# A change to a kernel

A Trainium2 kernel in Tile for eight cores. Each change is traced through the code before it is run; then its result is given, and at the end why.

## The inputs

From the reference program:

~~~python
D_MODEL = 1024
BATCH = 1
SEQ = 512
DEPTH = 2
N_MEM = 256
RMS_EPS = 1e-6
N_SUBNORMS = 6
ML_HEADS = 4
ML_QK_DIM = D_MODEL // 2 // ML_HEADS
ML_V_DIM = D_MODEL // ML_HEADS
ML_CHUNK = 64
ML_GATE_CAP = 15.0
ML_IN_WIDTH = 2 * ML_HEADS * ML_QK_DIM + 2 * D_MODEL + 2 * ML_HEADS
SB_HEADS = 16
SB_HEAD_DIM = D_MODEL // SB_HEADS
SB_BLOCK = 128
XA_HEADS = 4
XA_HEAD_DIM = D_MODEL // XA_HEADS
D_FF = -(-8 * D_MODEL // (3 * 256)) * 256
N_ML_LAYERS = (DEPTH + 1) // 2
N_SB_LAYERS = DEPTH // 2
kernel_name = "hybrid_mlstm_stickbreak_memxattn_trunk"
_drawn_inputs = setup_float32
def setup_float32(seed: int = 0) -> dict:
    key = jax.random.key(0)
    ks = jax.random.split(key, 16)
    def w(k, shape, fan_in):
        return jax.random.normal(k, shape, jnp.float32) * (fan_in ** -0.5)
    x = jax.random.normal(ks[0], (BATCH, SEQ, D_MODEL), jnp.float32)
    mem = jax.random.normal(ks[1], (BATCH, N_MEM, D_MODEL), jnp.float32)
    mem_norm_gain = 1.0 + 0.02 * jax.random.normal(ks[2], (D_MODEL,), jnp.float32)
    norm_gains = 1.0 + 0.02 * jax.random.normal(ks[3], (DEPTH, N_SUBNORMS, D_MODEL), jnp.float32)
    ml_w_in = w(ks[4], (N_ML_LAYERS, D_MODEL, ML_IN_WIDTH), D_MODEL)
    kb1, kb2 = jax.random.split(ks[5])
    b_in = 0.01 * jax.random.normal(kb1, (N_ML_LAYERS, ML_HEADS), jnp.float32)
    b_f = jnp.linspace(3.0, 6.0, ML_HEADS)[None, :] + 0.01 * jax.random.normal(kb2, (N_ML_LAYERS, ML_HEADS), jnp.float32)
    ml_b_gate = jnp.concatenate([b_in, b_f], axis=-1)
    ml_head_gain = 1.0 + 0.02 * jax.random.normal(ks[6], (N_ML_LAYERS, D_MODEL), jnp.float32)
    ml_w_out = w(ks[7], (N_ML_LAYERS, D_MODEL, D_MODEL), D_MODEL)
    sb_w_qkv = w(ks[8], (N_SB_LAYERS, D_MODEL, 3 * D_MODEL), D_MODEL)
    sb_w_out = w(ks[9], (N_SB_LAYERS, D_MODEL, D_MODEL), D_MODEL)
    xa_w_q = w(ks[10], (DEPTH, D_MODEL, D_MODEL), D_MODEL)
    xa_w_kv = w(ks[11], (DEPTH, D_MODEL, 2 * D_MODEL), D_MODEL)
    xa_w_o = w(ks[12], (DEPTH, D_MODEL, D_MODEL), D_MODEL)
    ffn_w_gate_up = w(ks[13], (DEPTH, D_MODEL, 2 * D_FF), D_MODEL)
    ffn_w_down = w(ks[14], (DEPTH, D_FF, D_MODEL), D_FF)
    return {"x": x, "mem": mem, "mem_norm_gain": mem_norm_gain, "norm_gains": norm_gains,
            "ml_w_in": ml_w_in, "ml_b_gate": ml_b_gate, "ml_head_gain": ml_head_gain, "ml_w_out": ml_w_out,
            "sb_w_qkv": sb_w_qkv, "sb_w_out": sb_w_out,
            "xa_w_q": xa_w_q, "xa_w_kv": xa_w_kv, "xa_w_o": xa_w_o,
            "ffn_w_gate_up": ffn_w_gate_up, "ffn_w_down": ffn_w_down}
def setup_float32(seed=0):
    import zlib
    import numpy as np
    out = dict(_drawn_inputs(seed))
    spreads = {}
    factors = {}
    for name, (base, spread) in spreads.items():
        noise = np.random.default_rng([zlib.crc32(name.encode()), seed]).standard_normal(out[name].shape)
        drawn = base * np.exp(spread * noise) if base else spread * noise
        out[name] = __import__('jax').numpy.asarray(drawn.astype(out[name].dtype))
    for name, factor in factors.items():
        out[name] = (out[name] * factor).astype(out[name].dtype)
    return out
def setup_inputs():
    return {k: jnp.asarray(v).astype(jnp.bfloat16) for k, v in setup_float32(0).items()}
~~~

## The kernel

This version passes the check below. Parts that the changes do not touch are left out, as marked.

~~~python
from concourse import mybir
import concourse.bass as bass
BF = mybir.dt.bfloat16
F32 = mybir.dt.float32
AF = mybir.ActivationFunctionType
ALU = mybir.AluOpType
AX = mybir.AxisListType
G8 = [list(range(8))]
EPS = 1e-6
NEG = -1.0e30
CAP = 5.0e14
LNEXP = "natural_log_exp_and_others"
EXPTANH = "exp_and_others"
H4 = ("core_a", "core_b")
ALL = ("core_a", "core_b", "hbm")
def input_shard_spec():
    return {
        "mem": (None, "hbm", None),
        "xa_w_q": (None, None, H4),
        "xa_w_o": (None, H4, None),
        "ffn_w_down": (None, ALL, None),
        "ml_head_gain": (None, ALL),
    }
def kernel(tc, ins, outs):
    nc = tc.nc
    with (
        tc.sbuf_pool(name="const", bufs=1) as cp,
        tc.sbuf_pool(name="wt", bufs=1) as wp,
        tc.sbuf_pool(name="act", bufs=1) as ap,
        tc.psum_pool(name="ps", bufs=8) as pp,
    ):
        with tc.manual_schedule():
            body(tc, nc, ins, outs, cp, wp, ap, pp)
def body(tc, nc, ins, outs, cp, wp, ap, pp):
    uid = [0]
    gate = [None]
    def load(out, in_):
        d = nc.sync.dma_start(out=out, in_=in_)
        if gate[0] is not None:
            tc.add_manual_dep(
                d.ins,
                gate[0].ins.name,
                mybir.DependencyInfo(mybir.DependencyClass.Sync, mybir.DependencyReason.DATA),
                reason="load after",
            )
            gate[0] = None
        return d
    def ps(shape, dt=F32):
        uid[0] += 1
        return pp.tile(shape, dt, name=f"ps{uid[0]}", tag="ps")
    def sb(shape, dt=BF, name="t", tag=None, bufs=None, pool=None):
        uid[0] += 1
        kw = {}
        if tag is not None:
            kw["tag"] = tag
        if bufs is not None:
            kw["bufs"] = bufs
        return (pool or ap).tile(shape, dt, name=f"{name}{uid[0]}", **kw)
    V, S, T, G = nc.vector, nc.scalar, nc.tensor, nc.gpsimd
# ... lines 60 to 68 left out
    vh = vpid // 2
    def run(*gens):
        for g in gens:
            for _ in g:
                pass
    def kview(a):
        return a.rearrange("(k p) n -> p k n", p=128)
# ... lines 76 to 91 left out
    def load_xa(l):
        w = sb([128, 8, 768], BF, "wxa", pool=wp, tag="A", bufs=1)
        load(out=w[:, :, 0:256], in_=kview(ins["xa_w_kv"][l][:, bass.ds(hid * 256, 256)]))
        load(out=w[:, :, 256:512], in_=kview(ins["xa_w_q"][l]))
        load(out=w[:, :, 512:768], in_=kview(ins["xa_w_kv"][l][:, bass.ds(hid * 256 + 1024, 256)]))
        wo = sb([128, 2, 1024], BF, "wxo", pool=wp, tag="wxo", bufs=2)
        load(out=wo[:], in_=ins["xa_w_o"][l].rearrange("(d p) n -> p d n", p=128))
        wxa.append((w, wo))
    def load_out(name):
        w = sb([128, 8, 1024], BF, "wout", pool=wp, tag="wout", bufs=1)
        yield w
        for q in range(4):
            load(out=w[:, 2 * q : 2 * q + 2, :], in_=kview(ins[name][0])[:, 2 * q : 2 * q + 2, :])
            yield
    ffw = []
    def load_gu(l):
        wgu = sb([128, 8, 704], BF, "wgu", pool=wp, tag="wgu", bufs=1)
        g = ins["ffn_w_gate_up"][l]
        ffw.append([wgu, None])
        for kk in range(2):
            for c in range(2):
                load(
                    out=wgu[:, 4 * kk : 4 * kk + 4, 352 * c : 352 * c + 352],
                    in_=kview(g[512 * kk : 512 * kk + 512, bass.ds(pid * 352 + 2816 * c, 352)]),
                )
                yield
    def load_dn(l):
        wdn = sb([128, 3, 1024], BF, "wdn", pool=wp, tag="wdn", bufs=1)
        d = ins["ffn_w_down"][l]
        load(out=wdn[:, 0:2, :], in_=kview(d[0:256, :]))
        load(out=wdn[0:96, 2, :], in_=d[256:352, :])
        ffw[l][1] = wdn
# ... lines 124 to 129 left out
    gu0 = load_gu(0)
    next(gu0)
    next(gu0)
    def load_sb():
        wsb = sb([128, 8, 384], BF, "wsb", pool=wp, tag="win")
        for j in range(3):
            load(out=wsb[:, :, 128 * j : 128 * j + 128], in_=kview(ins["sb_w_qkv"][0][:, bass.ds(pid * 128 + 1024 * j, 128)]))
        return wsb
    def tri(dt, cmp, base, pat, cm, fill, init, name):
        t = sb([128, 128], dt, name, pool=cp)
        G.memset(t[:], init)
        G.affine_select(out=t[:], in_=t[:], compare_op=cmp, fill=fill, base=base, pattern=[[pat, 128]], channel_multiplier=cm)
        return t
    def const(shape, dt, v, name):
        t = sb(shape, dt, name, pool=cp)
        V.memset(t[:], v)
        return t
# ... lines 147 to 170 left out
    o1024 = const([128, 128], BF, 1.0 / 1024, "o1024")
    ones = const([128, 128], BF, 1.0, "ones")
    o256 = const([128, 128], BF, 1.0 / 256, "o256")
    nones = const([128, 128], BF, -1.0, "nones")
    def act(out, in_, f, scale=1.0, bias=None, accum=None):
        kw = {}
        if accum is not None:
            kw["accum_out"] = accum
        return S.activation(out, in_, f, bias=(zc[: in_.shape[0], :] if bias is None else bias), scale=scale, **kw)
    def rstd_of(out, ss, scale):
        tmp = sb(list(out.shape), F32, "lnv", tag=f"lnv{'_'.join(map(str, out.shape))}", bufs=2)
        act(tmp[:], ss, AF.Ln, scale=scale, bias=epsc[: out.shape[0], :])
        act(out, tmp[:], AF.Exp, scale=-0.5)
    mm = T.matmul
    def warm(n):
        if n <= 0:
            return
        p = ps([128, 512])
        for _ in range(n):
            mm(p[:], lhsT=ident[:], rhs=ident[:].unsqueeze(1).broadcast_to([128, 4, 128]), start=True, stop=True)
    def s8(t):
        return t.rearrange("p (s f) -> p s f", s=8)
    def fl(t):
        return t.rearrange("p a b c -> p a (b c)")
    def coll(*dsts):
        return tc.collective(replica_groups=G8, shared_outs=list(dsts), sems=len(dsts))
    def a2a(cc, i, dst, src):
        inc = cc.remote_dma_broadcast_einops(dst, src, remote_sem=cc.sems[i], rearrange="R p S f -> S p R f")
        cc.wait_inc(cc.sems[i], inc, acquire=[dst])
    def ag(cc, i, dst, src):
        inc = cc.remote_dma_broadcast_einops(dst, src, remote_sem=cc.sems[i], repeat="R p f -> S p R f")
        cc.wait_inc(cc.sems[i], inc, acquire=[dst])
    warm(4)
    ssx = sb([128, 4], F32, "ssx")
# ... lines 205 to 209 left out
    GT = sb([128, 96], F32, "GT", pool=cp)
    V.tensor_copy(GT[:], gps[:])
    G2 = sb([128, 9], F32, "G2", pool=cp)
    def gain(l, i):
        return GT[:, (l * 6 + i) * 8 : (l * 6 + i) * 8 + 8]
    def gb(l, i, n, k0=0, nk=8):
        return gain(l, i)[:, k0 : k0 + nk].unsqueeze(2).broadcast_to([128, nk, n])
    for i in range(4):
# ... lines 218 to 235 left out
    for i in range(4):
# ... lines 237 to 240 left out
        V.scalar_tensor_tensor(gall[:, i, 0:1], vp[:, bass.ds(vh + 128, 1)], rs, bsel[:, 0:1], ALU.mult, ALU.add)
        V.scalar_tensor_tensor(gall[:, i, 1:2], vp[:, bass.ds(vh + 132, 1)], rs, bsel[:, 1:2], ALU.mult, ALU.add)
        S.mul(Vt[:, i, :], vp[:, 0:128], rs)
    qT = sb([128, 512], BF, "qT", tag="c512", bufs=4)
    kT = sb([128, 512], BF, "kT", tag="c512", bufs=4)
    og = sb([128, 512], BF, "og", tag="c512", bufs=4)
    def proj(c0):
        p = ps([128, 512])
        for k in range(8):
            mm(p[:], lhsT=wml[:, k, c0 : c0 + 128], rhs=hT[:, k, :], start=(k == 0), stop=(k == 7))
        return p
    memT = sb([128, 8, 128], BF, "memT", pool=cp)
    def mem_T(hf):
        tp = ps([128, 4, 128], BF)
        for k in range(4):
            T.transpose(tp[:, k, :], memn[:, 512 * hf + 128 * k : 512 * hf + 128 * k + 128], ident[:])
        V.tensor_tensor(
            memT[:, 4 * hf : 4 * hf + 4, :], tp[:], G2[:, 4 * hf : 4 * hf + 4].unsqueeze(2).broadcast_to([128, 4, 128]), ALU.mult
        )
    AB = {}
    def xa_kv(l, c0):
        w = wxa[l][0]
        t = sb([128, 2, 128], BF, "kvT", tag="kvT", bufs=2)
        p = ps([128, 2, 128])
        for d in range(2):
            for k in range(8):
                mm(p[:, d, :], lhsT=w[:, k, c0 + 128 * d : c0 + 128 * d + 128], rhs=memT[:, k, :], start=(k == 0), stop=(k == 7))
        return p, t
    def xa_A(l):
        w = wxa[l][0]
        kp, KT = xa_kv(l, 0)
        tps = []
        for d in range(2):
            tp = ps([128, 1024], BF)
            for k in range(8):
                T.transpose(tp[:, 128 * k : 128 * k + 128], w[:, k, 256 + 128 * d : 384 + 128 * d], ident[:])
            tps.append(tp)
        yield
        wqT = sb([128, 2, 1024], BF, "wqT", tag="wqT", bufs=1)
        V.tensor_scalar(KT[:], kp[:], 1.0 / 16, None, ALU.mult)
        for d in range(2):
            V.tensor_copy(wqT[:, d, 0:512], tps[d][:, 0:512])
            S.copy(wqT[:, d, 512:1024], tps[d][:, 512:1024])
        yield
        Aloc = sb([128, 8, 128], BF, "Aloc", tag="Aloc", bufs=1)
        AB["A", l] = Aloc
        pa = []
        for hf in range(2):
            p = ps([128, 4, 128])
            for k in range(4):
                for d in range(2):
                    mm(p[:, k, :], lhsT=wqT[:, d, 512 * hf + 128 * k : 512 * hf + 128 * k + 128], rhs=KT[:, d, :], start=(d == 0), stop=(d == 1))
            pa.append(p)
        yield
        for hf in range(2):
            if hf:
                yield
            V.tensor_tensor(
                Aloc[:, 4 * hf : 4 * hf + 4, :], pa[hf][:], gain(l, 2)[:, 4 * hf : 4 * hf + 4].unsqueeze(2).broadcast_to([128, 4, 128]), ALU.mult
            )
        yield
    def xa_B(l):
        wo = wxa[l][1]
        vp, VT = xa_kv(l, 512)
        yield
        V.tensor_copy(VT[:], vp[:])
        yield
        Bloc = sb([128, 1024], BF, "Bloc", tag="Bloc", bufs=1)
        AB["B", l] = Bloc
        pb = []
        for hf in range(2):
            p = ps([128, 512])
            for d in range(2):
                mm(p[:], lhsT=VT[:, d, :], rhs=wo[:, d, 512 * hf : 512 * hf + 512], start=(d == 0), stop=(d == 1))
            pb.append(p)
            yield
        V.tensor_copy(Bloc[:, 0:512], pb[0][:])
        yield
        AB["Bi", l] = S.copy(Bloc[:, 512:1024], pb[1][:])
        yield
    def xa_bufs(l):
        AB["AA", l] = sb([128, 8, 1024], BF, "Aall", pool=wp, tag="Aall", bufs=1)
        AB["BB", l] = sb([128, 8, 1024], BF, "Ball", pool=wp, tag="Ball", bufs=1)
    def send_B(cc, i, l, hf):
        ag(cc, i, AB["BB", l][:, :, 512 * hf : 512 * hf + 512], AB["B", l][:, 512 * hf : 512 * hf + 512])
    def send_A(cc, i, l, hf):
        ag(cc, i, AB["AA", l][:, :, 512 * hf : 512 * hf + 512], AB["A", l][:, 4 * hf : 4 * hf + 4, :].rearrange("p k m -> p (k m)"))
    GGs = {}
    def gg(l, i, l2, i2):
        if (l, i) not in GGs:
            t = sb([128, 8], F32, "gg", pool=cp)
            V.tensor_tensor(t[:], gain(l, i), gain(l2, i2), ALU.mult)
            GGs[l, i] = t
        return GGs[l, i]
    def bc8(t, f0, nf):
        return t[:, f0 : f0 + nf].unsqueeze(2).broadcast_to([128, nf, 64])
    PIECES = ((0, 4), (4, 2), (6, 2))
    class Post:
        def __init__(self, xT, l, i, nxt=None):
            self.xT, self.l, self.i, self.nxt = xT, l, i, nxt
            self.p = ps([128, 64])
            self.yg = sb([128, 8, 64], BF, "yg", tag="yg", bufs=1)
            self.g = gain(l, i)
            self.pend = []
            self.pi = []
            self.n = 0
            if nxt is not None:
                self.G = gg(l, i, *nxt)
                self.xg = sb([128, 8, 64], BF, "xg", tag="xg", bufs=1)
                V.tensor_tensor(self.xg[:], xT[:], gb(*nxt, 64), ALU.mult)
                self.ygg = sb([128, 8, 64], BF, "ygg", tag="ygg", bufs=1)
        def piece(self, y, f0, nf):
            sq = sb([128, nf, 64], BF, "sq", tag=f"sq{nf}", bufs=1 if nf == 4 else 2)
            self.pi.append(act(sq[:], y, AF.Square))
            c = slice(f0, f0 + nf)
            if self.nxt is not None:
                V.tensor_tensor(self.ygg[:, c, :], y, bc8(self.G, f0, nf), ALU.mult)
            V.tensor_tensor(self.yg[:, c, :], y, bc8(self.g, f0, nf), ALU.mult)
            self.pend.append((sq, nf))
        def stats(self):
            for sq, nf in self.pend:
                for k in range(nf):
                    mm(self.p[:], lhsT=o1024[:], rhs=sq[:, k, :], start=(self.n == 0), stop=(self.n == 7))
                    self.n += 1
            self.pend = []
        def end(self, wm=0, parts=((0, 4), (4, 4))):
            if self.nxt is not None:
                parts = HP
            self.stats()
            warm(wm)
            r = sb([128, 64], BF, "rr", tag="rr", bufs=2)
            rstd_of(r[:], self.p[:], 1.0)
            def rb(n):
                return r[:].unsqueeze(1).broadcast_to([128, n, 64])
            self.h = None
            if self.nxt is not None:
                self.h = sb([128, 8, 64], BF, "hl", tag="hl", bufs=1)
                t = sb([128, 8, 64], BF, "tt", tag="tt", bufs=2)
                def tt(f0, nf):
                    V.tensor_tensor(t[:, f0 : f0 + nf, :], self.ygg[:, f0 : f0 + nf, :], rb(nf), ALU.mult)
                tt(*parts[0])
                tt(*parts[1])
                for n, (f0, nf) in enumerate(parts):
                    if n == 2:
                        tt(f0, nf)
                    self.hi = V.tensor_tensor(self.h[:, f0 : f0 + nf, :], self.xg[:, f0 : f0 + nf, :], t[:, f0 : f0 + nf, :], ALU.add)
                parts = ((0, 8),)
            xn = sb([128, 8, 64], BF, "xT", tag="xT", bufs=2)
            t = sb([128, 8, 64], BF, "tt", tag="tt", bufs=2)
            for f0, nf in parts:
                V.tensor_tensor(t[:, f0 : f0 + nf, :], self.yg[:, f0 : f0 + nf, :], rb(nf), ALU.mult)
            for f0, nf in parts:
                V.tensor_tensor(xn[:, f0 : f0 + nf, :], self.xT[:, f0 : f0 + nf, :], t[:, f0 : f0 + nf, :], ALU.add)
            self.x = xn
            return xn
    def gemm64(w, rhs, po):
        for n, (f0, nf) in enumerate(PIECES):
            y = ps([128, nf, 64])
            for f in range(nf):
                F = f0 + f
                for m, r in enumerate((0, 1, 4, 5, 2, 3, 6, 7)):
                    mm(y[:, f, :], lhsT=w[:, r, 128 * F : 128 * F + 128], rhs=rhs(r), start=(m == 0), stop=(m == 7))
            if n:
                po.stats()
            po.piece(y[:], f0, nf)
    HP = ((0, 2), (2, 2), (4, 4))
    def gather(po, l, i, fill=None):
        xT = po.x
        h01 = sb([128, 2, 8, 2, 64], BF, "hg", tag="hg", bufs=2)
        h2 = sb([128, 8, 4, 64], BF, "hg", tag="hg", bufs=2)
        hg = [h01[:, 0], h01[:, 1], h2[:]]
        rg = sb([128, 8, 64], BF, "rg", tag="rg", bufs=1)
        with coll(*[fl(t) for t in hg], rg[:]) as cc:
            for q, (k0, nk) in enumerate(HP):
                ag(cc, q, fl(hg[q]), po.h[:, k0 : k0 + nk, :].rearrange("p k t -> p (k t)"))
            sq = sb([128, 8, 64], BF, "sqx", tag="sqx", bufs=1)
            V.tensor_tensor(sq[:], xT[:], xT[:], ALU.mult)
            p = ps([128, 64])
            for k in range(8):
                mm(p[:], lhsT=o1024[:], rhs=sq[:, k, :], start=(k == 0), stop=(k == 7))
            r = sb([128, 64], BF, "rr", tag="rr", bufs=2)
            rstd_of(r[:], p[:], 1.0)
            ag(cc, 3, rg[:], r[:])
            if fill is not None:
                fill()
        def hk(k):
            q = 0 if k < 2 else 1 if k < 4 else 2
            return hg[q][:, :, k - HP[q][0], :]
        return hk, rg
    def xattn(xT, l):
        A, B = AB["AA", l], AB["BB", l]
        sq = sb([128, 8, 64], BF, "sqx", tag="sqx", bufs=1)
        V.tensor_tensor(sq[:], xT[:], xT[:], ALU.mult)
        sps = []
        for h in range(2):
            sp = ps([128, 256])
            for k in range(8):
                for hf in range(2):
                    mm(
                        sp[64 * hf : 64 * hf + 64, :],
                        lhsT=xT[:, k, :],
                        rhs=A[:, 4 * hf + 2 * h : 4 * hf + 2 * h + 2, 128 * k : 128 * k + 128],
                        start=(k == 0),
                        stop=(k == 7),
                        tile_position=(0, 64 * hf),
                    )
            sps.append(sp)
            if h == 0:
                st = ps([128, 2])
                for hf in range(2):
                    for k in range(8):
                        mm(st[64 * hf : 64 * hf + 64, 0:1], lhsT=sq[:, k, :], rhs=o1024[:, 0:1], start=(k == 0), stop=(k == 7), tile_position=(0, 64 * hf))
                r = sb([128, 1], F32, "xr", tag="xr", bufs=2)
                rstd_of(r[:], st[:, 0:1], 1.0)
        PT = sb([128, 4, 128], BF, "PT", tag="PT", bufs=1)
        Ps, dgs = [], []
        for h in range(2):
            sp = sps[h]
            mx = sb([128, 1], F32, "mx", tag="mx", bufs=2)
            V.tensor_reduce(mx[:], sp[:], AX.X, ALU.max, negate=True)
            V.tensor_scalar(mx[:], mx[:], r[:], None, ALU.mult)
            P = sb([128, 256], BF, "P", tag="P", bufs=2)
            sm = sb([128, 1], F32, "sm", tag="sm", bufs=2)
            act(P[:], sp[:], AF.Exp, scale=r[:], bias=mx[:], accum=sm[:])
            Ps.append((P, sm))
        for h in range(2):
            P, sm = Ps[h]
            rc = sb([128, 1], F32, "rc", tag="rc", bufs=2)
            dg = sb([128, 128], BF, "dg", tag="dg", bufs=2)
            V.reciprocal(rc[:], sm[:])
            V.tensor_scalar(dg[:], ident[:], rc[:], None, ALU.mult)
            dgs.append(dg)
        warm(4)
        tps = []
        for h in range(2):
            tp = ps([128, 2, 128])
            for c in range(2):
                mm(tp[:, c, :], lhsT=Ps[h][0][:, 128 * c : 128 * c + 128], rhs=dgs[h][:], start=True, stop=True)
            if h == 0:
                S.copy(PT[:, 0:2, :], tp[:])
            else:
                V.tensor_copy(PT[:, 2:4, :], tp[:])
        po = Post(xT, l, 3, (l, 4))
        gemm64(B, lambda R: PT[:, R % 4, 64 * (R // 4) : 64 * (R // 4) + 64], po)
        po.end(6)
        return po
    def ffn(po0, l, tail=None, loads=None, nxt=None):
        hk, rg = gather(po0, l, 4)
        po = Post(po0.x, l, 5, nxt)
        S.preload_act_table_set(EXPTANH)
        wgu, wdn = ffw[l]
        aT = sb([128, 3, 512], BF, "aT", tag="aT", bufs=1)
        rgf = rg[:].rearrange("p s t -> p (s t)")
        GU = []
        def gu(i, p, c0, k0, nk=4):
            n = 128 if i < 2 else 96
            for k in range(k0, k0 + nk):
                mm(p[0:n, :], lhsT=wgu[:, k, c0 + 128 * i : c0 + 128 * i + n], rhs=hk(k), start=(k == 0), stop=(k == 7))
        for i in range(3):
            n = 128 if i < 2 else 96
            gp, up = ps([128, 512]), ps([128, 512])
            if i == 0:
                for k0, nk in HP:
                    gu(i, gp, 0, k0, nk)
                    gu(i, up, 352, k0, nk)
            else:
                gu(i, gp, 0, 0)
                gu(i, gp, 0, 4)
                gu(i, up, 352, 0)
                gu(i, up, 352, 4)
            gs = sb([128, 512], BF, "gs", tag="gs", bufs=2)
            gsi = V.tensor_tensor(gs[0:n, :], gp[0:n, :], rgf[0:n, :], ALU.mult)
            if i == 0 and loads is not None:
                loads(gsi)
            th = sb([128, 512], BF, "th", tag="thb", bufs=2)
            act(th[0:n, :], gs[0:n, :], AF.Tanh, scale=0.5)
            g1 = sb([128, 512], BF, "g1", tag="g1", bufs=2)
            V.tensor_tensor(g1[0:n, :], gs[0:n, :], rgf[0:n, :], ALU.mult)
            g2 = sb([128, 512], BF, "g2", tag="g2", bufs=2)
            V.scalar_tensor_tensor(g2[0:n, :], th[0:n, :], 1.0, g1[0:n, :], ALU.add, ALU.mult)
            V.scalar_tensor_tensor(aT[0:n, i, :], up[0:n, :], 0.5, g2[0:n, :], ALU.mult, ALU.mult)
        S.preload_act_table_set(LNEXP)
        PF = ((0, 2), (2, 2), (4, 2), (6, 1), (7, 1))
        rcvs = [sb([128, 8, nf, 64], BF, "frcv", tag=f"frcv{nf}", bufs=nf + 1) for _, nf in PF]
        pd = [ps([128, 512]) for _ in range(3)]
        for F in range(3):
            for i in range(2):
                mm(pd[F][:], lhsT=wdn[:, i, 128 * F : 128 * F + 128], rhs=aT[:, i, :], start=(i == 0), stop=False)
        with coll(*[fl(t[:]) for t in rcvs]) as cc:
            for q, (f0, nf) in enumerate(PF):
                snd = sb([128, 8, nf, 64], BF, "fsnd", tag="fsnd" if q == 2 else f"fsnd{nf}", bufs=1 if q == 2 else 2)
                for f in range(nf):
                    F = f0 + f
                    if F < 3:
                        p = pd[F]
                    else:
                        p = ps([128, 512])
                        for i in range(2):
                            mm(p[:], lhsT=wdn[:, i, 128 * F : 128 * F + 128], rhs=aT[:, i, :], start=(i == 0), stop=False)
                    mm(p[:], lhsT=wdn[0:96, 2, 128 * F : 128 * F + 128], rhs=aT[0:96, 2, :], start=False, stop=True)
                    V.tensor_copy(snd[:, 0:4, f, :], s8(p[:])[:, 0:4, :])
                    S.copy(snd[:, 4:8, f, :], s8(p[:])[:, 4:8, :])
                a2a(cc, q, fl(rcvs[q][:]), fl(snd[:]))
        for q, (f0, nf) in enumerate(PF):
            y = ps([128, nf, 64])
            for R in range(8):
                mm(y[:], lhsT=ident[:], rhs=rcvs[q][:, R, :, :], start=(R == 0), stop=(R == 7))
            po.piece(y[:], f0, nf)
        po.stats()
        if tail is not None:
            tail(po)
        po.end(0, ((0, 2), (2, 2), (4, 2), (6, 2)))
        return po
    def finish(xT):
        fo = sb([64, 4, 8, 256], BF, "fo", pool=wp, tag="wout", bufs=1)
        dst = outs[0][0].rearrange("(r t) d -> t r d", t=64)
        with coll(*[fo[:, q, :, :] for q in range(4)]) as cc:
            for q in range(4):
                fp = ps([64, 256], BF)
                for k in range(2):
                    T.transpose(fp[:, 128 * k : 128 * k + 128], xT[:, 2 * q + k, :], ident[:])
                fin = sb([64, 256], BF, "fin", tag="fin", bufs=4)
                if q % 2 == 0:
                    V.tensor_copy(fin[:], fp[:])
                else:
                    S.copy(fin[:], fp[:])
                ag(cc, q, fo[:, q, :, :], fin[:])
        for q in range(4):
            (sync if q % 2 == 0 else nc.scalar).dma_start(out=dst[:, :, 256 * q : 256 * q + 256], in_=fo[:, q, :, :])
    V.tensor_scalar(gall[:], gall[:], 600.0, None, ALU.min)
    ge = sb([128, 4, 2], F32, "ge")
    act(ge[:], gall[:], AF.Exp, scale=2.0 / 15)
    V.tensor_scalar(ge[:], ge[:], 1.0, None, ALU.add)
    rc = sb([128, 4, 2], F32, "rcg")
    V.reciprocal(rc[:], ge[:])
    ef = sb([128, 4], F32, "ef")
    act(ef[:], rc[:, :, 1], AF.Exp, scale=30.0, bias=n15[:])
    ig = sb([128, 4], F32, "ig")
    V.tensor_scalar(ig[:], rc[:, :, 0], -30.0, 15.0, ALU.mult, ALU.add)
    lfn = sb([128, 4], F32, "lfn")
    act(lfn[:], ef[:], AF.Ln, bias=onec[:])
    rbp = ps([128, 512])
    for i in range(4):
        mm(rbp[:, 128 * i : 128 * i + 128], lhsT=rsb[:, i : i + 1].broadcast_to([128, 128]), rhs=ident[:], start=True, stop=True)
    rb = sb([128, 512], BF, "rb", tag="c512", bufs=4)
    S.copy(rb[:], rbp[:])
    memn = sb([128, 1024], BF, "memn", tag="Bloc", bufs=1)
    ssm = sb([128, 1], F32, "ssm")
    junk = sb([128, 1024], BF, "junk", tag="junk", bufs=1)
    act(junk[:], memt[:], AF.Square, accum=ssm[:])
    rsm = sb([128, 1], F32, "rsm")
    rstd_of(rsm[:], ssm[:], 1.0 / 1024)
    kp = proj(264)
    V.tensor_copy(kT[:], kp[:])
# ... lines 595 to 598 left out
    mm(cf[:, 3:4], lhsT=onesf[:], rhs=lfn[:, 0:1], start=False, stop=True)
    V.tensor_tensor(asw[:, :, 0], ig[:], cf[:], ALU.add)
    V.tensor_copy(asw[:, :, 32], cf[:])
    V.tensor_scalar(memn[:], memt[:], rsm[:], None, ALU.mult)
    qp = ps([128, 512])
    def qproj(a, b):
        for k in range(a, b):
            mm(qp[:], lhsT=wml[:, k, 136:264], rhs=hT[:, k, :], start=(k == 0), stop=(k == 7))
# ... lines 607 to 610 left out
    V.tensor_tensor_scan(Rw[0:1, :], arow[0:1, :], zc[0:1, :].broadcast_to([1, 512]), 0.0, ALU.max, ALU.max)
    S.copy(Rw[32:33, :], arow[32:33, :])
    asb = sb([128, 4], F32, "asb")
    V.scalar_tensor_tensor(asb[:], lnx[:], -0.5, asw[:, :, 0], ALU.mult, ALU.add)
    gps2 = ps([128, 9], BF)
    T.transpose(gps2[:], grow2[:], ident[0:9, 0:9])
# ... lines 617 to 624 left out
    s2 = ps([128, 512])
    for j, (t, o) in enumerate(((s0, 0), (s1, 0), (s2, 0), (s2, 256))):
        w = 512 - 128 * j
        mm(t[:, o : o + w], lhsT=kT[:, 128 * j : 128 * j + 128], rhs=qT[:, 128 * j : 512], start=True, stop=True, skip_group_check=True)
        sps.append(t[:, o : o + w])
    Ds = [sb([128, 512 - 128 * j], BF, "DT", tag=f"w{512 - 128 * j}", bufs=4) for j in range(4)]
    for j in range(3):
        act(Ds[j][:, 128:], Mb[:, 128 * j + 128 : 512], AF.Exp, bias=asb[:, j : j + 1])
    mem_T(0)
    mem_T(1)
# ... lines 635 to 643 left out
    for j in range(4):
        w = 512 - 128 * j
        act(Ds[j][:, 0:128], Mb[:, 128 * j : 128 * j + 128], AF.Exp, bias=asb[:, j : j + 1])
        PTm.append(sb([128, w], BF, "PTm", tag=f"w{w}", bufs=4))
    def ptm(j):
        V.tensor_tensor(PTm[j][:], sps[j], Ds[j][:], ALU.mult)
# ... lines 650 to 655 left out
    ptm(3)
    oe = sb([128, 512], F32, "oe", tag="th", bufs=2)
    act(oe[:], oc[:], AF.Exp, scale=-1.0)
    act(oe[:], oe[:], AF.Ln, bias=onec[:])
    act(og[:], oe[:], AF.Exp, scale=-1.0)
    emb = sb([128, 512], BF, "emb", tag="c512", bufs=4)
    act(emb[:], nmb[:], AF.Exp)
    den = ps([128, 512])
    num = ps([128, 512])
    for t, L in ((den, lambda j: ones[:]), (num, lambda j: Vt[:, j, :])):
        for j in range(4):
            mm(t[:, 128 * j : 512], lhsT=L(j), rhs=PTm[j][:], start=(j == 0), stop=(j == 3))
    dab = sb([128, 512], BF, "dab", tag="c512", bufs=4)
    act(dab[:], den[:], AF.Abs)
    snd = sb([128, 8, 3, 64], BF, "msnd", tag="fsnd", bufs=1)
    V.tensor_copy(snd[:, :, 1, :], s8(num[:]))
    V.scalar_tensor_tensor(snd[:, :, 0, :], s8(num[:]), G2[:, 8:9], s8(og[:]), ALU.mult, ALU.mult)
    snl = V.scalar_tensor_tensor(snd[:, :, 2, :], s8(emb[:]), CAP, s8(dab[:]), ALU.min, ALU.max)
    xa_bufs(0)
    fA, fB = xa_A(0), xa_B(0)
    rcv = sb([128, 8, 3, 64], BF, "mrcv", tag="aT", bufs=1)
    xT = sb([128, 8, 64], BF, "xT", tag="xT", bufs=2)
    with coll(fl(rcv[:]), AB["AA", 0][:, :, 0:512], AB["AA", 0][:, :, 512:1024], AB["BB", 0][:, :, 0:512], AB["BB", 0][:, :, 512:1024]) as cc:
        a2a(cc, 0, fl(rcv[:]), fl(snd[:]))
        next(fA)
        next(fA)
        gate[0] = snl
        next(gu0)
        next(fA)
        zsq = sb([128, 4, 64], BF, "zsq")
        act(zsq[:], rcv[:, 0:8:2, 2, :], AF.Square, scale=EPS ** 0.5)
        usq = sb([128, 8, 64], BF, "usq", tag="sqx", bufs=1)
        V.tensor_tensor(usq[:], rcv[:, :, 1, :], rcv[:, :, 1, :], ALU.mult)
        next(fA)
        send_A(cc, 1, 0, 0)
        hs = ps([128, 4, 64])
        mm(hs[:], lhsT=ident[:], rhs=zsq[:], start=True, stop=False)
        mm(hs[:], lhsT=o256[:], rhs=usq[:, 0:8:2, :], start=False, stop=False)
        mm(hs[:], lhsT=o256[:], rhs=usq[:, 1:8:2, :], start=False, stop=True)
        lnh = sb([128, 4, 64], F32, "lnh")
        act(lnh[:], hs[:], AF.Ln)
        rh = sb([128, 4, 64], BF, "rh")
        act(rh[:], lnh[:], AF.Exp, scale=-0.5)
        next(fA)
        send_A(cc, 2, 0, 1)
        xT0p = ps([128, 512], BF)
        for k in range(8):
            T.transpose(xT0p[:, 64 * k : 64 * k + 64], xo[:, 128 * k : 128 * k + 128], ident[0:64, 0:64])
        next(fB)
        S.copy(xT[:], s8(xT0p[:]))
        hN = sb([128, 8, 64], BF, "hN", tag="hN", bufs=1)
        for e in range(2):
            V.tensor_tensor(hN[:, e:8:2, :], rcv[:, e:8:2, 0, :], rh[:], ALU.mult)
        next(fB)
        po = Post(xT, 0, 1)
        gemm64(wout0, lambda r: hN[:, r, :], po)
        next(fB)
        po.stats()
        next(fB)
        next(fB)
        send_B(cc, 3, 0, 0)
        x = po.end()
        next(fB)
        send_B(cc, 4, 0, 1)
        gate[0] = AB["Bi", 0]
        run(gu0)
    po = xattn(x, 0)
    fA, fB = xa_A(1), xa_B(1)
    def loads0(first):
        gate[0] = first
        w = load_sb()
        load_xa(1)
        late.append(w)
    def loads1(po):
        gate[0] = po.pi[2]
        for _ in range(3):
            next(gu1)
    gu1 = load_gu(1)
    def fill1(po):
        loads1(po)
        next(fA)
    late = []
    wo1 = load_out("sb_w_out")
    wout1 = next(wo1)
    gate[0] = po.pi[0]
    load_dn(0)
    next(wo1)
    next(wo1)
    po = ffn(po, 0, fill1, loads0, (1, 0))
    wsb = late[0]
    hk, rg = gather(po, 1, 0, lambda: next(fA))
    po = Post(po.x, 1, 1)
    xa_bufs(1)
    S.preload_act_table(AF.Softplus)
    rgf = rg[:].rearrange("p s t -> p (s t)")
    qs = sb([128, 512], BF, "qs", tag="c512", bufs=4)
    ks = sb([128, 512], BF, "ks", tag="c512", bufs=4)
    vs = sb([128, 4, 128], BF, "vs")
    qk = [ps([128, 512]), ps([128, 512])]
    for k0, nk in HP:
        for c in range(2):
            for k in range(k0, k0 + nk):
                qk1 = mm(qk[c][:], lhsT=wsb[:, k, 128 * c : 128 * c + 128], rhs=hk(k), start=(k == 0), stop=(k == 7))
        if k0 == 0:
            gate[0] = qk1
            run(wo1)
            run(gu1)
            load_dn(1)
    rcol = ps([128, 4])
    for i in range(4):
        mm(rcol[:, i : i + 1], lhsT=rgf[0:1, 128 * i : 128 * i + 128], rhs=prowb[:, 0:1], start=True, stop=True)
    V.scalar_tensor_tensor(qs[:], qk[0][:], 0.125, rgf, ALU.mult, ALU.mult)
    for e in (256, 0):
        V.tensor_tensor(ks[:, e : e + 256], qk[1][:, e : e + 256], rgf[:, e : e + 256], ALU.mult)
    rcs = sb([128, 4], F32, "rcs")
    V.tensor_copy(rcs[:], rcol[:])
    def vproj(i):
        p = ps([128, 128])
        for k in range(8):
            for e in range(2):
                mm(p[64 * e : 64 * e + 64, :], lhsT=hk(k)[:, 2 * i + e, :], rhs=wsb[:, k, 256:384], start=(k == 0), stop=(k == 7), tile_position=(0, 64 * e))
        V.tensor_scalar(vs[:, i, :], p[:], rcs[:, i : i + 1], None, ALU.mult)
    Zb = {}
# ... lines 779 to 785 left out
    W = (512, 384, 384)
    SP, AT = {}, {}
    def zj(t, j):
        return t[:, 256:384] if j == 3 else t[:, 0 : 512 - 128 * j]
    for h in range(2):
        e = 64 * h
        for b in (2, 1, 0):
            for j in ((0,), (1,), (2, 3))[b]:
                mm(zj(Zb[h, b], j), lhsT=ks[e : e + 64, 128 * j : 128 * j + 128], rhs=qs[e : e + 64, 128 * j : 512], start=False, stop=True, skip_group_check=True)
            s = sb([128, W[b]], BF, "SP", tag=("w512", "w384", "w384b")[b], bufs=4)
            act(s[:], Zb[h, b][:, 0 : W[b]], AF.Softplus)
            SP[h, b] = s
    S.preload_act_table_set(LNEXP)
    def spj(h, j):
        return zj(SP[h, min(j, 2)], j)
    def accum(h):
        for b in (2, 1, 0):
            for j in ((0,), (1,), (3, 2))[b]:
                zz = zj(Zb[h, b], j)
                for i in range(3, j, -1):
                    mm(zz[:, 128 * (i - j) :], lhsT=nones[:], rhs=spj(h, i), start=False, stop=False, skip_group_check=True)
                mm(zz, lhsT=ntri[:], rhs=spj(h, j), start=False, stop=True, skip_group_check=True)
            a = sb([128, W[b]], BF, "AT", tag=("w512", "w384", "w384b")[b], bufs=4)
            act(a[:], Zb[h, b][:, 0 : W[b]], AF.Exp)
            AT[h, b] = a
    next(fA)
    next(fA)
    next(fA)
    vproj(1)
    vproj(2)
    vproj(3)
    accum(0)
    next(fB)
    next(fB)
    accum(1)
    on = ps([128, 512])
# ... lines 822 to 824 left out
    osn = sb([128, 8, 64], BF, "osn")
    osi = V.tensor_copy(osn[:], s8(on[:]))
    orc = sb([128, 8, 64], BF, "orc", tag="hN", bufs=1)
    with coll(AB["AA", 1][:, :, 0:512], AB["AA", 1][:, :, 512:1024], orc[:], AB["BB", 1][:, :, 0:512], AB["BB", 1][:, :, 512:1024]) as cc:
        send_A(cc, 0, 1, 0)
        send_A(cc, 1, 1, 1)
        a2a(cc, 2, orc[:], osn[:])
        next(fB)
        next(fB)
        next(fB)
        send_B(cc, 3, 1, 0)
        next(fB)
        send_B(cc, 4, 1, 1)
    gemm64(wout1, lambda r: orc[:, r, :], po)
    po = xattn(po.end(), 1)
    po = ffn(po, 1)
    xT = po.x
    finish(xT)
~~~

## The check

Each version is built for the chip and then run in the instruction-level simulator with its race detector on. The run must end, and the outputs must be finite and agree with the reference within bounds. A version can fail by a data race, a semaphore race, a deadlock, NaN or inf, wrong values, a read of memory that it has not written, or a refusal by the build. The simulator fills memory that was never written with NaN and refuses most reads of bytes that still belong to an earlier tile. Tile gives a tile its slot at its first write; tiles of one tag take their slots in the order in which the code first writes them, while other ready work may be reordered; a deadlock over slots is found when the kernel is built. The race detector takes semaphore waits and drains, with what follows from them, as order. Queue order serves between TensorE's matmuls and transposes, except in the row-tile case below; on another engine it does not order a compute instruction's write after an earlier compute instruction's read, whatever the distance. It also counts as data races, when nothing orders them, two engines on one PSUM bank and 32-partition quadrant, reads included; two matmuls from different row tiles of one tiling mode into one bank and quadrant; and two Pool instructions in which different Q7 cores both read or both write the same 16 partitions, the cores being counted from each operand's start partition. A wait on an engine's compute instruction covers its earlier compute instructions. Most reads of SBUF or PSUM bytes last written under another tensor's name are refused, padding included.

## Change 1, to the kernel above

~~~diff
--- before.py
+++ after.py
@@ -336,7 +336,8 @@
         return t[:, f0 : f0 + nf].unsqueeze(2).broadcast_to([128, nf, 64])
     PIECES = ((0, 4), (4, 2), (6, 2))
     class Post:
-        def __init__(self, xT, l, i, nxt=None):
+        def __init__(self, xT, l, i, nxt=None, sg=None):
+            self.sg = sg
             self.xT, self.l, self.i, self.nxt = xT, l, i, nxt
             self.p = ps([128, 64])
             self.yg = sb([128, 8, 64], BF, "yg", tag="yg", bufs=1)
@@ -347,7 +348,10 @@
             if nxt is not None:
                 self.G = gg(l, i, *nxt)
                 self.xg = sb([128, 8, 64], BF, "xg", tag="xg", bufs=1)
-                V.tensor_tensor(self.xg[:], xT[:], gb(*nxt, 64), ALU.mult)
+                for k0 in (0, 4):
+                    V.tensor_tensor(self.xg[:, k0 : k0 + 4, :], xT[:, k0 : k0 + 4, :], gb(*nxt, 64, k0, 4), ALU.mult)
+                    if sg is not None and k0 == 0:
+                        ag(sg.cc, 0, fl(sg.xg), flk(self.xg[:, 0:4, :]))
                 self.ygg = sb([128, 8, 64], BF, "ygg", tag="ygg", bufs=1)
         def piece(self, y, f0, nf):
             sq = sb([128, nf, 64], BF, "sq", tag=f"sq{nf}", bufs=1 if nf == 4 else 2)
@@ -355,6 +359,8 @@
             c = slice(f0, f0 + nf)
             if self.nxt is not None:
                 V.tensor_tensor(self.ygg[:, c, :], y, bc8(self.G, f0, nf), ALU.mult)
+                if self.sg is not None and f0 == 0:
+                    ag(self.sg.cc, 1, fl(self.sg.yg), flk(self.ygg[:, 0:4, :]))
             V.tensor_tensor(self.yg[:, c, :], y, bc8(self.g, f0, nf), ALU.mult)
             self.pend.append((sq, nf))
         def stats(self):
@@ -365,11 +371,12 @@
             self.pend = []
         def end(self, wm=0, parts=((0, 4), (4, 4))):
             if self.nxt is not None:
-                parts = HP
+                parts = HP if self.sg is None else HS
             self.stats()
             warm(wm)
             r = sb([128, 64], BF, "rr", tag="rr", bufs=2)
             rstd_of(r[:], self.p[:], 1.0)
+            self.r = r
             def rb(n):
                 return r[:].unsqueeze(1).broadcast_to([128, n, 64])
             self.h = None
@@ -381,7 +388,7 @@
                 tt(*parts[0])
                 tt(*parts[1])
                 for n, (f0, nf) in enumerate(parts):
-                    if n == 2:
+                    if n >= 2:
                         tt(f0, nf)
                     self.hi = V.tensor_tensor(self.h[:, f0 : f0 + nf, :], self.xg[:, f0 : f0 + nf, :], t[:, f0 : f0 + nf, :], ALU.add)
                 parts = ((0, 8),)
@@ -403,12 +410,42 @@
             if n:
                 po.stats()
             po.piece(y[:], f0, nf)
-    HP = ((0, 2), (2, 2), (4, 4))
+    HP = ((0, 1), (1, 1), (2, 2), (4, 4))
+    HS = ((4, 2), (6, 2), (0, 4))
+    def flk(t):
+        return t.rearrange("p k t -> p (k t)")
+    def gview(t, o, nk):
+        return t[:, 512 * o : 512 * (o + nk)].rearrange("p (r k t) -> p r k t", r=8, k=nk)
+    class Split:
+        def __init__(self):
+            a = sb([128, 4096], BF, "hg", tag="hg", bufs=2)
+            b = sb([128, 4096], BF, "hg", tag="hg", bufs=2)
+            self.xg, self.yg = gview(a, 0, 4), gview(a, 4, 4)
+            self.h = [gview(b, 0, 2), gview(b, 2, 2), gview(b, 4, 4)]
+            self.rg = sb([128, 8, 2, 64], BF, "rg", tag="rg", bufs=1)
+            self.cm = coll(fl(self.xg), fl(self.yg), *[fl(t) for t in self.h], fl(self.rg[:]))
+            self.cc = self.cm.__enter__()
+        def hk(self, k):
+            q = 2 if k < 4 else k // 2 - 2
+            return self.h[q][:, :, k - HS[q][0], :]
+        def finish(self, po):
+            for q, (k0, nk) in enumerate(HS):
+                ag(self.cc, 2 + q, fl(self.h[q]), flk(po.h[:, k0 : k0 + nk, :]))
+            sq = sb([128, 8, 64], BF, "sqx", tag="sqx", bufs=1)
+            V.tensor_tensor(sq[:], po.x[:], po.x[:], ALU.mult)
+            p = ps([128, 64])
+            for k in range(8):
+                mm(p[:], lhsT=o1024[:], rhs=sq[:, k, :], start=(k == 0), stop=(k == 7))
+            r = sb([128, 2, 64], BF, "rl", tag="rl", bufs=1)
+            rstd_of(r[:, 0, :], p[:], 1.0)
+            i = V.tensor_tensor(r[:, 1, :], r[:, 0, :], po.r[:], ALU.mult)
+            ag(self.cc, 5, fl(self.rg[:]), flk(r[:]))
+            self.cm.__exit__(None, None, None)
+            return i
     def gather(po, l, i, fill=None):
         xT = po.x
-        h01 = sb([128, 2, 8, 2, 64], BF, "hg", tag="hg", bufs=2)
-        h2 = sb([128, 8, 4, 64], BF, "hg", tag="hg", bufs=2)
-        hg = [h01[:, 0], h01[:, 1], h2[:]]
+        hb = sb([128, 4096], BF, "hg", tag="hg", bufs=2)
+        hg = [gview(hb, k0, nk) for k0, nk in HP]
         rg = sb([128, 8, 64], BF, "rg", tag="rg", bufs=1)
         with coll(*[fl(t) for t in hg], rg[:]) as cc:
             for q, (k0, nk) in enumerate(HP):
@@ -420,17 +457,18 @@
                 mm(p[:], lhsT=o1024[:], rhs=sq[:, k, :], start=(k == 0), stop=(k == 7))
             r = sb([128, 64], BF, "rr", tag="rr", bufs=2)
             rstd_of(r[:], p[:], 1.0)
-            ag(cc, 3, rg[:], r[:])
+            ag(cc, len(HP), rg[:], r[:])
             if fill is not None:
                 fill()
         def hk(k):
-            q = 0 if k < 2 else 1 if k < 4 else 2
+            q = (0, 1, 2, 2, 3, 3, 3, 3)[k]
             return hg[q][:, :, k - HP[q][0], :]
         return hk, rg
     def xattn(xT, l):
         A, B = AB["AA", l], AB["BB", l]
         sq = sb([128, 8, 64], BF, "sqx", tag="sqx", bufs=1)
         V.tensor_tensor(sq[:], xT[:], xT[:], ALU.mult)
+        po = Post(xT, l, 3, (l, 4), Split())
         sps = []
         for h in range(2):
             sp = ps([128, 256])
@@ -480,43 +518,70 @@
                 S.copy(PT[:, 0:2, :], tp[:])
             else:
                 V.tensor_copy(PT[:, 2:4, :], tp[:])
-        po = Post(xT, l, 3, (l, 4))
         gemm64(B, lambda R: PT[:, R % 4, 64 * (R // 4) : 64 * (R // 4) + 64], po)
-        po.end(6)
         return po
     def ffn(po0, l, tail=None, loads=None, nxt=None):
-        hk, rg = gather(po0, l, 4)
+        sg = po0.sg
+        hk = sg.hk
+        wgu = ffw[l][0]
+        X, Y = [ps([128, 512]), ps([128, 512])], [ps([128, 512]), ps([128, 512])]
+        def g0(P, c, rhs, ks, start, stop):
+            for k in ks:
+                mm(P[c][:], lhsT=wgu[:, k, 352 * c : 352 * c + 128], rhs=rhs(k), start=(k == start), stop=(k == stop))
+        g0(X, 0, lambda k: sg.xg[:, :, k, :], (0, 1), 0, 7)
+        po0.stats()
+        g0(X, 0, lambda k: sg.xg[:, :, k, :], (2, 3), 0, 7)
+        g0(X, 1, lambda k: sg.xg[:, :, k, :], range(4), 0, 7)
+        g0(Y, 0, lambda k: sg.yg[:, :, k, :], range(4), 0, 3)
+        g0(Y, 1, lambda k: sg.yg[:, :, k, :], range(4), 0, 3)
+        po0.end()
+        last = sg.finish(po0)
+        if loads is not None:
+            loads(last)
         po = Post(po0.x, l, 5, nxt)
         S.preload_act_table_set(EXPTANH)
-        wgu, wdn = ffw[l]
+        wdn = ffw[l][1]
         aT = sb([128, 3, 512], BF, "aT", tag="aT", bufs=1)
-        rgf = rg[:].rearrange("p s t -> p (s t)")
-        GU = []
-        def gu(i, p, c0, k0, nk=4):
+        rg = sg.rg
+        def v8(t, n):
+            return t[0:n, :].rearrange("p (s t) -> p s t", s=8)
+        def gu(i, p, c0):
             n = 128 if i < 2 else 96
-            for k in range(k0, k0 + nk):
-                mm(p[0:n, :], lhsT=wgu[:, k, c0 + 128 * i : c0 + 128 * i + n], rhs=hk(k), start=(k == 0), stop=(k == 7))
+            for k in (4, 5, 6, 7, 0, 1, 2, 3):
+                mm(p[0:n, :], lhsT=wgu[:, k, c0 + 128 * i : c0 + 128 * i + n], rhs=hk(k), start=(k == 4), stop=(k == 3))
         for i in range(3):
             n = 128 if i < 2 else 96
-            gp, up = ps([128, 512]), ps([128, 512])
+            rx, rr = rg[0:n, :, 0, :], rg[0:n, :, 1, :]
+            def t512(name, tag=None):
+                return sb([128, 512], BF, name, tag=tag or name, bufs=2)
             if i == 0:
-                for k0, nk in HP:
-                    gu(i, gp, 0, k0, nk)
-                    gu(i, up, 352, k0, nk)
+                for q in range(2):
+                    for c in range(2):
+                        g0(X, c, hk, (4 + 2 * q, 5 + 2 * q), 0, 7)
+                fs = []
+                for c in range(2):
+                    b = t512("g2")
+                    V.tensor_tensor(v8(b, n), v8(Y[c], n), rr, ALU.mult)
+                    a = t512("g1")
+                    V.tensor_tensor(v8(a, n), v8(X[c], n), rx, ALU.mult)
+                    f = t512("gs")
+                    V.tensor_tensor(f[:], a[:], b[:], ALU.add)
+                    fs.append(f)
+                    if c == 0:
+                        th = t512("thb")
+                        act(th[:], f[:], AF.Tanh, scale=0.5)
+                g1, up = fs
             else:
-                gu(i, gp, 0, 0)
-                gu(i, gp, 0, 4)
-                gu(i, up, 352, 0)
-                gu(i, up, 352, 4)
-            gs = sb([128, 512], BF, "gs", tag="gs", bufs=2)
-            gsi = V.tensor_tensor(gs[0:n, :], gp[0:n, :], rgf[0:n, :], ALU.mult)
-            if i == 0 and loads is not None:
-                loads(gsi)
-            th = sb([128, 512], BF, "th", tag="thb", bufs=2)
-            act(th[0:n, :], gs[0:n, :], AF.Tanh, scale=0.5)
-            g1 = sb([128, 512], BF, "g1", tag="g1", bufs=2)
-            V.tensor_tensor(g1[0:n, :], gs[0:n, :], rgf[0:n, :], ALU.mult)
-            g2 = sb([128, 512], BF, "g2", tag="g2", bufs=2)
+                gp, up = ps([128, 512]), ps([128, 512])
+                gu(i, gp, 0)
+                gu(i, up, 352)
+                gs = t512("gs")
+                V.tensor_tensor(v8(gs, n), v8(gp, n), rx, ALU.mult)
+                th = t512("thb")
+                act(th[0:n, :], gs[0:n, :], AF.Tanh, scale=0.5)
+                g1 = t512("g1")
+                V.tensor_tensor(v8(g1, n), v8(gs, n), rx, ALU.mult)
+            g2 = t512("g2")
             V.scalar_tensor_tensor(g2[0:n, :], th[0:n, :], 1.0, g1[0:n, :], ALU.add, ALU.mult)
             V.scalar_tensor_tensor(aT[0:n, i, :], up[0:n, :], 0.5, g2[0:n, :], ALU.mult, ALU.mult)
         S.preload_act_table_set(LNEXP)
@@ -539,7 +604,7 @@
                             mm(p[:], lhsT=wdn[:, i, 128 * F : 128 * F + 128], rhs=aT[:, i, :], start=(i == 0), stop=False)
                     mm(p[:], lhsT=wdn[0:96, 2, 128 * F : 128 * F + 128], rhs=aT[0:96, 2, :], start=False, stop=True)
                     V.tensor_copy(snd[:, 0:4, f, :], s8(p[:])[:, 0:4, :])
-                    S.copy(snd[:, 4:8, f, :], s8(p[:])[:, 4:8, :])
+                    lev = S.copy(snd[:, 4:8, f, :], s8(p[:])[:, 4:8, :])
                 a2a(cc, q, fl(rcvs[q][:]), fl(snd[:]))
         for q, (f0, nf) in enumerate(PF):
             y = ps([128, nf, 64])
@@ -548,7 +613,7 @@
             po.piece(y[:], f0, nf)
         po.stats()
         if tail is not None:
-            tail(po)
+            tail(lev)
         po.end(0, ((0, 2), (2, 2), (4, 2), (6, 2)))
         return po
     def finish(xT):
@@ -680,7 +745,7 @@
         next(fA)
         next(fA)
         gate[0] = snl
-        next(gu0)
+        run(gu0)
         next(fA)
         zsq = sb([128, 4, 64], BF, "zsq")
         act(zsq[:], rcv[:, 0:8:2, 2, :], AF.Square, scale=EPS ** 0.5)
@@ -717,30 +782,25 @@
         x = po.end()
         next(fB)
         send_B(cc, 4, 0, 1)
-        gate[0] = AB["Bi", 0]
-        run(gu0)
     po = xattn(x, 0)
     fA, fB = xa_A(1), xa_B(1)
+    wo1 = load_out("sb_w_out")
+    wout1 = next(wo1)
+    gu1 = load_gu(1)
     def loads0(first):
         gate[0] = first
+        load_dn(0)
         w = load_sb()
         load_xa(1)
         late.append(w)
-    def loads1(po):
-        gate[0] = po.pi[2]
-        for _ in range(3):
-            next(gu1)
-    gu1 = load_gu(1)
-    def fill1(po):
-        loads1(po)
+        next(wo1)
+        next(wo1)
+    def fill1(last):
+        gate[0] = last
+        next(gu1)
+        next(gu1)
         next(fA)
     late = []
-    wo1 = load_out("sb_w_out")
-    wout1 = next(wo1)
-    gate[0] = po.pi[0]
-    load_dn(0)
-    next(wo1)
-    next(wo1)
     po = ffn(po, 0, fill1, loads0, (1, 0))
     wsb = late[0]
     hk, rg = gather(po, 1, 0, lambda: next(fA))
~~~

### Trace

1. Hunks in order.
- `Post` gains `sg`. `xg` is written in two halves, and sends 0 and 1 leave from `__init__` and `piece`.
- `end` takes parts from `HP` or `HS`, keeps `self.r`, and uses `n >= 2`.
- `HP` has four parts. `HS`, `flk`, `gview` and `Split` are new (tag `hg` 2 x 8 KiB, `rg` 2 KiB, `rl` 256 B, six semaphores).
- `gather` uses one `hg` tile and five semaphores.
- `xattn` builds `Post` early and drops `po.end(6)`.
- `ffn` starts its first gate/up block in `X`, `Y`, then calls `end` and `finish`.
- `tail(lev)`; `run(gu0)` moves earlier; `load_dn(0)`, two `wo1` loads and one `gu1` load move.

2. Arithmetic of the split. `h = xg + ygg*r`. X takes `xg` for k 0..3 and `h` for k 4..7, and Y takes `ygg` for k 0..3. Then `f = X*rx + Y*rr` with `rr` from `r[:, 0, :] * po.r[:]`. This equals `rx * W.h`, since r is per token and commutes with the contraction. For i=0, `g1, up = fs` both already carry rx. The other blocks carry rx once in `gs` and once more in `g1` for the raw `up`. `aT = 0.5*up*(1+tanh(g/2))*g` agrees in both.

3. Does each accumulation group start and stop once? `g0(X, 0, ..., (0, 1), 0, 7)` starts at k=0. Then come (2,3), later (4,5) and (6,7), stopping at 7. X[1] is `range(4)`, then 4..7. Y starts at 0 and stops at 3. `gu` runs 4,5,6,7,0,1,2,3 with start at 4 and stop at 3. `po0.stats()` falls between parts of X[0], but its tile is another bank; the Trainium skill's PSUM page says a first matmul clears only its own bank and quadrants. No partial sum is lost.

4. Statistics count. `gemm64` calls stats at n=1 (four squares, n 0..3) and n=2 (two, 4..5). `ffn` calls `po0.stats()` for 6..7, stopping at 7. `end` then finds `pend` empty and `rstd_of` reads a finished bank.

5. Views. `gview(a, 0, 4)` is columns 0:2048 and `gview(a, 4, 4)` 2048:4096, each 8 x 4 x 64. In `b`: 0:1024, 1024:2048, 2048:4096. In `gather` the parts are 0:512, 512:1024, 1024:2048, 2048:4096. These are disjoint and `fl` gives [128, 8, nk*64], matching `flk` sources of nk*64. `Split.hk`: k=4 gives q 0 offset 0, k=7 gives q 1 offset 1, k=3 gives q 2 offset 3. `gather`'s `hk`: k=0 q 0, k=1 q 1, k=3 q 2 offset 1, k=7 q 3 offset 3. Each is right. `rg` is [128, 8, 2, 64] and its source `rl` is [128, 128]; both halves are written before send 5.

6. Do sends read unwritten data? Send 0 follows the write of `xg[:, 0:4]`. Send 1 follows `ygg[:, 0:4]` when f0 is 0 and nf is 4. In `end` with HS, tt runs (4,2), (6,2), then (0,4) at n=2, each before its `h` add. With HP of four, tt runs parts 0, 1, then 2 and 3. All eight blocks of `h` exist before `finish` or `gather` sends them.

7. Semaphores: `coll` gets xg, yg, three h and rg, six destinations; indices 0, 1, 2..4, 5 are each used once. `gather` has four plus rg at `len(HP)` = 4. Is another collective open meanwhile? The main `with` closes before `xattn(x, 0)`, and the layer-1 one before `gemm64(wout1...)`. `finish` exits before the `a2a` collective of `ffn`. None nest.

8. Could cores wait on each other for ever? Every core sends xg before its score matmuls and ygg after its first piece. TensorE meets the X reads of xg only after the whole `gemm64`, and Y reads later still. `h` depends on local statistics placed before X's k 2,3; PE order then has nothing remote that needs a peer's later step. No cycle there.

9. Slots of `hg`: in the split and `gather` the first writes run a0, b0, hb, a1, b1 over two slots. hb needs a0 free: its last readers are X and Y, long before. a1 and b1 need b0 and hb; hb's last readers are `vproj`, issued before layer 1's `Split`. `rg` (one slot) was last read by `rcol`, `qs`, `ks`. Closed by those reads preceding.

10. PSUM slots: `Post.p` is made early but takes its bank only at `stats`. In order come y0, p, y1, y2, X0, X1, Y0, Y1: eight. The next is `finish`'s p, needing y0, whose readers in `piece` 0 precede. gp and up for i=1 take p's and y1's banks or similar freed ones. Nothing waits on a later TensorE instruction.

11. One-slot SBUF tags. `xg` of the feed-forward `Post` follows `po0.end` and the send; `yg` likewise follows. `rr` has two slots and `po.r` is read in `finish` before another `rr`. `g2` gets b0, b1, then the product: b0 was read in the add already. `gs` f0 and f1 are read by the `g2` and `aT` operations before i=1 and i=2 overwrite them. i=2 writes and reads 0:96 only.

12. Operand legality: `v8(Y[c], n)` is the only PSUM input, with `rr` from SBUF at the same start partition; output is bf16 in SBUF. The last `add` has two SBUF inputs at partition 0. Tanh runs after the EXPTANH preload; `end` and `finish` need Ln and Exp and come before it. All are ordinary forms.

13. Loads. gu0 had two chunks; `run(gu0)` gives the other two, gated once by `snl`. `loads0` fills `ffw[0][1]` before `wdn = ffw[l][1]`, since `loads(last)` stands first. For layer 1, `load_dn(1)` ran in the qk loop, whose `k0 == 0` still occurs once. wo1: two loads in `loads0`, two in `run(wo1)`. gu1: two in `fill1`, two in `run(gu1)`. `next(fA)` needs `wxa[1]`, appended in `loads0` earlier. `wgu` for layer 1 is written after its layer-0 readers, and its gate `lev` is an instruction already issued. No chunk is missing.

14. Space: `hg` stays at 16 KiB, `rg` grows by 1 KiB, `rl` adds 256 B, about 1.25 KiB. The total cannot be formed because tiles in left-out lines count. The visible weights come to roughly 95 KiB, which leaves ample but unproved room under the 208 KiB the skill's SBUF page gives.

15. Weighing: no printed line yields a race, a missing write or a wrong index. The riskiest new access is TensorE reading `sg.xg` and `sg.yg` from half of a tile while the other half still arrives; it closes with `cc.wait_inc(cc.sems[i], inc, acquire=[dst])` per view over disjoint columns. The residual risk is space and the longer-open collective. A pass is the forecast.

Verdict before the run: it passes the check (chance of passing: 85 in 100).

### Result

The version passed the check.

## Why change 1 passed

A near version read memory that it had not written, or went out of bounds:

~~~text
concourse.bass_interp.WorkerFailure: Worker process crashed during simulation: 1 (exit code 1), 2 (exit code 1), 3 (exit code 1), 4 (exit code 1), 5 (exit code 1), 6 (exit code 1), 7 (exit code 1), 8 (exit code 1)
Worker 1 raised RuntimeError: Attempt to read data for sbuf tensor tt257_1271 (id: 181) accessed memory that's potentially conflicting with
- tt184_944 (line 58, id: 130)
(The other workers' errors are in this exception's `raised`, and on stderr.)
~~~

From that version to this one:

~~~diff
--- before.py
+++ after.py
@@ -389,5 +389,5 @@
                 tt(*parts[1])
                 for n, (f0, nf) in enumerate(parts):
-                    if n == 2:
+                    if n >= 2:
                         tt(f0, nf)
                     self.hi = V.tensor_tensor(self.h[:, f0 : f0 + nf, :], self.xg[:, f0 : f0 + nf, :], t[:, f0 : f0 + nf, :], ALU.add)
~~~

The easiest place to break is `end`. `HP` grows to four parts while the loop keeps its old shape. `tt(*parts[0])` and `tt(*parts[1])` fill the first two parts of `t`, and every later part depends on the guard inside the loop.

The `Post` built in `ffn` for layer 0 has `nxt` of (1, 0) and no `sg`, so it uses `HP`: (0, 1), (1, 1), (2, 2), (4, 4). With `if n == 2:` only (2, 2) is multiplied inside the loop, and at n = 3 the add into `self.h` reads `t[:, 4:8, :]`, which nothing wrote. With `if n >= 2:` part (4, 4) is multiplied first.

The near version differs in that one line. Its message refuses a read of `tt257_1271` over bytes of `tt184_944`. Tag `tt` has two slots, so the reader is likely this `t` and the older tile likely an earlier `t` in the same slot. The rule is the stated check: most reads of bytes last written under another tensor's name are refused.

The kernel before the change had the same `n == 2` and was safe because `HP` had three parts. `HS` has three as well, so the attention `Post` was never exposed. On a chip the add would take stale bytes and give wrong values; not run.

The trace in hindsight. Step 6 decided it: "With HP of four, tt runs parts 0, 1, then 2 and 3", so every block of `h` exists before a send. That is the point where the near version broke, though step 15 ranked the `sg.xg` reads as riskier.

Step 10 is false in "In order come y0, p, y1, y2": `gemm64` calls `po.stats()` after the second block's matmuls, so the order is y0, y1, p, y2. The count of eight and the conclusion stand.

Step 14's space rested on left-out lines; its "roughly 95 KiB" compares with 93,184 bytes (91 KiB) for the printed tiles of the `wt` pool, `Aall` and `Ball` included and `hg` not. The pass settles that space suffices and that the longer-open collective finishes in the simulator.

To carry over. When a list of parts gets longer, run every loop over it to the last index and check that a guard written for the old length, such as `n == 2`, still fills each slice before it is read.
